# Early loading of two window-1 input weight blocks into memory idle during window 0, with a new key layout and relocated scratch areas

A Trainium2 kernel in raw Bass, reviewed for correctness before it was run.

## The reference

~~~python
import math
import jax, jax.numpy as jnp
from jax import lax
import numpy as np
D_MODEL = 1024
BATCH = 1
SEQ = 256
DEPTH = 2
N_MIXERS = 3
N_ATTN_LAYERS = len(range(0, DEPTH, N_MIXERS))
N_CONV_LAYERS = len(range(1, DEPTH, N_MIXERS))
N_SGU_LAYERS = len(range(2, DEPTH, N_MIXERS))
ATTN_HEADS = 8
ATTN_HEAD_DIM = D_MODEL // (2 * ATTN_HEADS)
Q_BLOCK = 128
REL_BUCKETS = 32
REL_MAX_DIST = 128
CONV_WIDTH = 3
SGU_CHUNK = 128
SGU_GROUPS = 8
SGU_GROUP_DIM = D_MODEL // SGU_GROUPS
PEER_HEADS = 8
PEER_NKEYS = 128
PEER_EXPERTS = PEER_NKEYS * PEER_NKEYS
PEER_KEY_DIM = 256
PEER_HALF = PEER_KEY_DIM // 2
PEER_TOPK = 16
PEER_TOKEN_BLOCK = 128
EPS = 1e-6
kernel_name = "hybrid_diffattn_shortconv_gmlp_peer"
F32 = jnp.float32
def rmsnorm(x, g):
    xf = x.astype(F32)
    y = xf * lax.rsqrt(jnp.mean(xf * xf, axis=-1, keepdims=True) + EPS)
    return (y * g.astype(F32)).astype(x.dtype)
def rel_bucket(dist):
    n = jnp.maximum(dist, 0)
    max_exact = REL_BUCKETS // 2
    nf = jnp.maximum(n, 1).astype(F32)
    large = max_exact + (jnp.log(nf / max_exact) / math.log(REL_MAX_DIST / max_exact)
                         * (REL_BUCKETS - max_exact)).astype(jnp.int32)
    large = jnp.minimum(large, REL_BUCKETS - 1)
    return jnp.where(n < max_exact, n, large)
def lambda_init_fn(layer_idx):
    return 0.8 - 0.6 * math.exp(-0.3 * layer_idx)
def diff_attention(h, w_qkv, q_gain, k_gain, lam_q1, lam_k1, lam_q2, lam_k2, sub_gain, w_o,
                   rel_bias, lam_init):
    B, S, D = h.shape
    H, DH = ATTN_HEADS, ATTN_HEAD_DIM
    qkv = h @ w_qkv
    q = rmsnorm(qkv[..., :D].reshape(B, S, H, 2, DH), q_gain)
    k = rmsnorm(qkv[..., D:2 * D].reshape(B, S, H, 2, DH), k_gain)
    v = qkv[..., 2 * D:].reshape(B, S, H, 2 * DH)
    lam = (jnp.exp(jnp.sum(lam_q1.astype(F32) * lam_k1.astype(F32)))
           - jnp.exp(jnp.sum(lam_q2.astype(F32) * lam_k2.astype(F32))) + lam_init)
    scale = DH ** -0.5
    pos = jnp.arange(S, dtype=jnp.int32)
    outs = []
    for blk in range(S // Q_BLOCK):
        start = blk * Q_BLOCK
        end = start + Q_BLOCK
        dist = pos[start:end, None] - pos[None, :end]
        bias = jnp.transpose(rel_bias[rel_bucket(dist)], (2, 0, 1)).astype(F32)
        logits = (jnp.einsum('bqhmd,bkhmd->bhmqk', q[:, start:end], k[:, :end]).astype(F32) * scale
                  + bias[None, :, None])
        logits = jnp.where(dist >= 0, logits, -jnp.inf)
        p = jax.nn.softmax(logits, axis=-1)
        attn = (p[:, :, 0] - lam * p[:, :, 1]).astype(v.dtype)
        outs.append(jnp.einsum('bhqk,bkhe->bqhe', attn, v[:, :end]))
    o = jnp.concatenate(outs, axis=1)
    o = rmsnorm(o, sub_gain) * (1.0 - lam_init)
    return o.reshape(B, S, D) @ w_o
def short_conv(h, w_in, conv_w, w_out):
    D = h.shape[-1]
    bcx = h @ w_in
    b_gate, c_gate, xin = bcx[..., :D], bcx[..., D:2 * D], bcx[..., 2 * D:]
    z = c_gate * xin
    zc = lax.conv_general_dilated(z, conv_w[:, None, :].astype(z.dtype), window_strides=(1,),
                                  padding=[(CONV_WIDTH - 1, 0)],
                                  dimension_numbers=('NWC', 'WIO', 'NWC'),
                                  feature_group_count=D)
    return (b_gate * zc) @ w_out
def spatial_gating_mlp(h, w_in, v_gain, w_s, b_s, w_out):
    B, S, D = h.shape
    z = jax.nn.gelu(h @ w_in)
    u, v = z[..., :D], rmsnorm(z[..., D:], v_gain)
    v = v.reshape(B, S // SGU_CHUNK, SGU_CHUNK, SGU_GROUPS, SGU_GROUP_DIM)
    mask = jnp.tril(jnp.ones((SGU_CHUNK, SGU_CHUNK), dtype=bool))
    w = jnp.where(mask[None], w_s, 0.0).astype(v.dtype)
    sv = (jnp.einsum('gts,bnsgc->bntgc', w, v)
          + jnp.transpose(b_s, (1, 0))[None, None, :, :, None])
    return (u * sv.reshape(B, S, D)) @ w_out
def peer_ffn(h, w_q, sub_keys, u_tab, v_tab):
    B, S, D = h.shape
    T = B * S
    xt = h.reshape(T, D)
    q = (xt @ w_q).reshape(T, PEER_HEADS, 2, PEER_HALF)
    s = jnp.einsum('thpd,hpkd->thpk', q, sub_keys).astype(F32)
    s_top, i_top = lax.top_k(s, PEER_TOPK)
    cand = (s_top[:, :, 0, :, None] + s_top[:, :, 1, None, :]).reshape(T, PEER_HEADS, -1)
    cand_idx = (i_top[:, :, 0, :, None] * PEER_NKEYS + i_top[:, :, 1, None, :]).reshape(T, PEER_HEADS, -1)
    best, pos = lax.top_k(cand, PEER_TOPK)
    idx = jnp.take_along_axis(cand_idx, pos, axis=-1)
    gates = jax.nn.softmax(best, axis=-1)
    def expert_block(args):
        xb, ib, gb = args
        act = jnp.einsum('chkd,cd->chk', u_tab[ib], xb)
        act = (jax.nn.gelu(act.astype(F32)) * gb).astype(xb.dtype)
        return jnp.einsum('chk,chkd->cd', act, v_tab[ib])
    nb = T // PEER_TOKEN_BLOCK
    out = lax.map(expert_block, (xt.reshape(nb, PEER_TOKEN_BLOCK, D),
                                 idx.reshape(nb, PEER_TOKEN_BLOCK, PEER_HEADS, PEER_TOPK),
                                 gates.reshape(nb, PEER_TOKEN_BLOCK, PEER_HEADS, PEER_TOPK)))
    return out.reshape(B, S, D)
def setup_inputs(seed: int = 0) -> dict:
    key = jax.random.key(seed)
    ks = iter(jax.random.split(key, 32))
    D = D_MODEL
    NA, NC, NS = N_ATTN_LAYERS, N_CONV_LAYERS, N_SGU_LAYERS
    DH = ATTN_HEAD_DIM
    def nrm(shape, scale):
        return jax.random.normal(next(ks), shape, F32) * scale
    return {
        "x": nrm((BATCH, SEQ, D), 1.0),
        "rel_bias": nrm((REL_BUCKETS, ATTN_HEADS), 0.5),
        "norm_mix": 1.0 + nrm((DEPTH, D), 0.02),
        "norm_ffn": 1.0 + nrm((DEPTH, D), 0.02),
        "attn_w_qkv": nrm((NA, D, 3 * D), D ** -0.5),
        "attn_q_gain": 1.0 + nrm((NA, DH), 0.02),
        "attn_k_gain": 1.0 + nrm((NA, DH), 0.02),
        "attn_lam_q1": nrm((NA, DH), 0.1),
        "attn_lam_k1": nrm((NA, DH), 0.1),
        "attn_lam_q2": nrm((NA, DH), 0.1),
        "attn_lam_k2": nrm((NA, DH), 0.1),
        "attn_sub_gain": 1.0 + nrm((NA, 2 * DH), 0.02),
        "attn_w_o": nrm((NA, D, D), D ** -0.5),
        "conv_w_in": nrm((NC, D, 3 * D), D ** -0.5),
        "conv_w": nrm((NC, CONV_WIDTH, D), CONV_WIDTH ** -0.5),
        "conv_w_out": nrm((NC, D, D), D ** -0.5),
        "sgu_w_in": nrm((NS, D, 2 * D), D ** -0.5),
        "sgu_v_gain": 1.0 + nrm((NS, D), 0.02),
        "sgu_w_s": nrm((NS, SGU_GROUPS, SGU_CHUNK, SGU_CHUNK), SGU_CHUNK ** -0.5),
        "sgu_b_s": 1.0 + nrm((NS, SGU_GROUPS, SGU_CHUNK), 0.02),
        "sgu_w_out": nrm((NS, D, D), D ** -0.5),
        "peer_w_q": nrm((DEPTH, D, PEER_HEADS * PEER_KEY_DIM), D ** -0.5),
        "peer_keys": nrm((DEPTH, PEER_HEADS, 2, PEER_NKEYS, PEER_HALF), PEER_HALF ** -0.5),
        "peer_u": nrm((DEPTH, PEER_EXPERTS, D), D ** -0.5),
        "peer_v": nrm((DEPTH, PEER_EXPERTS, D), 0.25),
    }
def reference(x, rel_bias, norm_mix, norm_ffn,
              attn_w_qkv, attn_q_gain, attn_k_gain, attn_lam_q1, attn_lam_k1, attn_lam_q2,
              attn_lam_k2, attn_sub_gain, attn_w_o,
              conv_w_in, conv_w, conv_w_out,
              sgu_w_in, sgu_v_gain, sgu_w_s, sgu_b_s, sgu_w_out,
              peer_w_q, peer_keys, peer_u, peer_v):
    h = x
    for i in range(DEPTH):
        m, j = i % N_MIXERS, i // N_MIXERS
        hn = rmsnorm(h, norm_mix[i])
        if m == 0:
            y = diff_attention(hn, attn_w_qkv[j], attn_q_gain[j], attn_k_gain[j],
                               attn_lam_q1[j], attn_lam_k1[j], attn_lam_q2[j], attn_lam_k2[j],
                               attn_sub_gain[j], attn_w_o[j], rel_bias, lambda_init_fn(i))
        elif m == 1:
            y = short_conv(hn, conv_w_in[j], conv_w[j], conv_w_out[j])
        else:
            y = spatial_gating_mlp(hn, sgu_w_in[j], sgu_v_gain[j], sgu_w_s[j], sgu_b_s[j],
                                   sgu_w_out[j])
        h = h + y
        h = h + peer_ffn(rmsnorm(h, norm_ffn[i]), peer_w_q[i], peer_keys[i], peer_u[i], peer_v[i])
    return h
_drawn_inputs = setup_inputs
def setup_inputs(seed=0):
    import zlib
    import numpy as np
    out = dict(_drawn_inputs(seed))
    spreads = {}
    factors = {'attn_lam_q2': 2.799, 'attn_lam_k2': 5.201, 'attn_lam_k1': 2.87}
    for name, (base, spread) in spreads.items():
        noise = np.random.default_rng([zlib.crc32(name.encode()), seed]).standard_normal(out[name].shape)
        drawn = base * np.exp(spread * noise) if base else spread * noise
        out[name] = __import__('jax').numpy.asarray(drawn.astype(out[name].dtype))
    for name, factor in factors.items():
        out[name] = (out[name] * factor).astype(out[name].dtype)
    return out
~~~

## The kernel before

This version passed the check below.

Parts that the change does not touch are left out, as marked.

~~~python
import math
from contextlib import ExitStack
import numpy as np
import concourse.bass as bass
from concourse import mybir
F32 = mybir.dt.float32
U32 = mybir.dt.uint32
ALU = mybir.AluOpType
ACT = mybir.ActivationFunctionType
AX = mybir.AxisListType
P = 128
D = 1024
SEQ = 256
DEPTH = 2
KT = D // P
HEADS = 8
DH = 64
BUCKETS = 32
MAX_DIST = 128
PH = 8
TOPK = 16
NKEYS = 128
EXPERTS = NKEYS * NKEYS
SLOTS = PH * TOPK
RING = 8
SPLIT = 2
WINDOWS = DEPTH * (SEQ // P)
ALL = WINDOWS * SLOTS
CHUNK = 512
EPS = 1e-6
LAM_INIT = 0.8 - 0.6 * math.exp(-0.3 * 0)
LOW = -3.0e38
MASKED = -1.0e30
# ... lines 34 to 41 left out
CONSTS = {}
# ... lines 43 to 45 left out
CONST_COLUMNS = sum(size for _, size in CONSTS.values())
# ... lines 47 to 49 left out
AT = (
# ... lines 51 to 63 left out
SECOND_HEAD = 0
FIRST_NORM = 8
LATE_RANK_PROJECT = {1: 0, 2: 25, 3: 50}
RANK_AT = {(1, 2): 133, (1, 3): 149}
HALF = KT // 2
RANK_PIECES = {(0, 1): 2, (0, 2): 2, (0, 3): 1, (1, 0): 2}
LATE_IN_PROJECT = {2: 9, 1: 17, 5: 33, 3: 41}
SHARED = {(1, "in", 0), (1, "in", 4), (1, "in", 5), (1, "out", 0), (1, "wq", 3),
          (3, "in", 2), (3, "in", 3), (3, "out", 0), (3, "out", 1), (3, "wq", 2), (3, "wq", 3)}
PARTS = 2
DEEP = KT // PARTS
WARM = 3
# ... lines 76 to 83 left out
class Pool:
    def __init__(self, banks, written, read):
        self.banks, self.written, self.read = banks, written, read
        self.number = {}
    def begin(self, key):
        self.number[key] = len(self.number)
    def bank(self, key):
        return self.banks[self.number[key] % 2]
    def read_sem(self, key):
# ... lines 93 to 103 left out
def build(nc, consts, x_rows, x_cols, bias_rows, ffn_rows, w_qkv, w_o, conv_w_in, conv_w_out, peer_w_q, peer_keys, peer_uv, out):
    with ExitStack() as ctx:
        def sb(name, shape, dt=F32):
            return ctx.enter_context(nc.sbuf_tensor(name, shape, dt))
        def psum(name):
            return ctx.enter_context(nc.psum_tensor(name, [P, 512], F32))
        def sem(name):
            return ctx.enter_context(nc.semaphore(name))
# ... lines 112 to 122 left out
        lam4 = of_const("lam").rearrange("p (i d) -> p i d", i=4)
        ring = sb("ring", [P, RING, 2 * D])
        stream = sb("stream", [P, KT * CHUNK])
        kept = sb("kept", [P, 2, KT * CHUNK])
        work = sb("work", [P, 5 * D])
        rows, scratch, kept_work = work[:, 0:3 * D], work[:, 3 * D:], work[:, D:]
        rows1 = sb("rows1", [P, 2 * D])
        spare = sb("spare", [P, KT * CHUNK])
        vrows = spare[:, 0:2 * D].rearrange("p (b d) -> p b d", b=2)
        bias = spare[:, 2 * D:].rearrange("p (h k) -> p h k", h=HEADS)
        kT = sb("kT", [P, HEADS * SEQ + 16])
        qTa = sb("qTa", [P, HEADS, P])
        yT = qTa
        xTm = rows1[:, D:2 * D].rearrange("p (k t) -> p k t", k=KT)
        ex = rows[:, D:3 * D].rearrange("p (i k) -> p i k", i=8)
        attn = scratch[:, 0:D].rearrange("p (i k) -> p i k", i=4)
        aT = scratch[:, D:2 * D].rearrange("p (b i q) -> p b i q", b=2, i=4)
        zT = kT[:, 0:KT * (SEQ + 2)].rearrange("p (c t) -> p c t", c=KT)
        kTh = kT[:, 0:HEADS * SEQ].rearrange("p (h t) -> p h t", h=HEADS)
        qT = sb("qT", [P, 4, P])
        keysT = sb("keysT", [P, 2 * PH, NKEYS])
        score = sb("score", [P, 2, 4, NKEYS])
        pick = sb("pick", [P, 4 * TOPK, TOPK])
        cand = pick[:, 0:2 * TOPK, :].rearrange("p (j a) c -> p j a c", j=2)
        top = sb("top", [P, 2 * PH, TOPK])
        top_i = sb("top_i", [P, 2 * PH, TOPK], U32)
        top_f = sb("top_f", [P, 2 * PH, TOPK])
        best = sb("best", [P, PH, TOPK])
# ... lines 151 to 179 left out
        pp, tt, ss, ff = pool_of("pp"), pool_of("tt"), pool_of("ss"), pool_of("ff", acc)
        x_in = [sem("x_in0"), sem("x_in1")]
        x_cols_in = [sem("x_cols_in0"), sem("x_cols_in1")]
        x_first_in = sem("x_first_in")
        const_in = sem("const_in")
        bias_in = sem("bias_in")
        gain_in = sem("gain_in")
        keys_in = sem("keys_in")
        w_in = {place: sem(f"w_in{place}") for place in range(2, 10)}
        w_first_in = [sem(f"w_first_in{i}") for i in range(4)]
        w_second_in = sem("w_second_in")
        warm_ready = sem("warm_ready")
        part_in = [sem(f"part_in{i}") for i in range(PARTS)]
        part_used = sem("part_used")
        v_first_used = sem("v_first_used")
        x_scaled = sem("x_scaled")
        mix_scaled = sem("mix_scaled")
        ffn_scaled = sem("ffn_scaled")
        h_ready = sem("h_ready")
# ... lines 199 to 222 left out
        out_done = sem("out_done")
        dve_step = sem("dve_step")
        out_dram = out.rearrange("a (b p) d -> (a b) p d", p=P)
        uv_dram = peer_uv.rearrange("l e d -> (l e) d")
        half_dram = peer_uv.rearrange("l e (s d) -> (l e s) d", s=2)
        in_dram = [w_qkv[0], conv_w_in[0]]
        out_w_dram = [w_o[0], conv_w_out[0]]
        STREAM = 0
        places = {STREAM: stream[:, :], 6: spare[:, :], 7: kept[:, 0, :], 8: kept[:, 1, :], 9: kept_work}
        for i in range(4):
            places[2 + i] = ring[:, 2 * i:2 * i + 2, :].rearrange("p r d -> p (r d)")
        loads = [(0, "in", 0, 4), (0, "in", 2, 5), (0, "in", 1, STREAM), (0, "in", 3, 3), (0, "in", 4, 2), (0, "in", 5, 7),
                 (0, "out", 0, 8), (0, "out", 1, STREAM), (0, "wq", 0, 5), (0, "wq", 1, STREAM)]
        loads += [(1, "in", 2, STREAM), (1, "in", 1, STREAM), (0, "wq", 2, STREAM), (1, "in", 3, STREAM), (0, "wq", 3, 7),
                  (1, "out", 1, STREAM), (1, "wq", 0, STREAM), (1, "wq", 1, STREAM), (1, "wq", 2, STREAM)]
        loads += [(2, "in", 2, 6), (2, "out", 0, 8), (2, "in", 4, STREAM), (2, "in", 3, 7), (2, "out", 1, 9), (2, "in", 5, STREAM), (2, "in", 0, STREAM),
                  (2, "in", 1, STREAM), (2, "wq", 0, STREAM), (2, "wq", 1, STREAM)]
        loads += [(3, "in", 4, STREAM), (2, "wq", 2, 6), (3, "in", 5, STREAM), (2, "wq", 3, 7), (3, "in", 0, STREAM), (3, "in", 1, STREAM),
                  (3, "wq", 0, STREAM), (3, "wq", 1, STREAM)]
        held_at = {}
        for place in places:
            for i, load in enumerate(load for load in loads if load[3] == place):
                held_at[load[:3]] = place, i
        def ring_at(s):
            return (2, 3, 6, 7, 4, 5, 0, 1)[s % RING]
        def slot(s):
            return ring[:, ring_at(s), :], uv_in[ring_at(s)], 16 * (s // RING + 1)
        def in_order(n):
            return sorted(range(6), key=lambda c: AT[n][f"in{c}"])
        def values_pool(n):
            return ss if n else ff
        def query_rows(n, c):
            if n == 0 and c < 3:
                return rows[:, 0:CHUNK] if c == 0 else rows[:, CHUNK:2 * CHUNK]
            return rows1[:, c % 2 * CHUNK:(c % 2 + 1) * CHUNK]
        def mixed_rows(n, c):
            if n == 0:
                return rows[:, c * CHUNK:(c + 1) * CHUNK] if c < 3 else rows1[:, 0:CHUNK]
            return rows1[:, c * CHUNK:(c + 1) * CHUNK]
        def held(n, what, c):
            return held_at[(n - 1 if (n, what, c) in SHARED else n, what, c)]
        def weights(n, what, c):
            place, before = held(n, what, c)
            return places[place].rearrange("p (k n) -> p k n", k=KT)
        def copied(eng, pool, *keys):
            for key in keys:
                eng.wait_ge(pool.read_sem(key), pool.times(key) + 1)
        def written(eng, pool, key):
            eng.wait_ge(pool.written_sem(key), pool.times(key) + 1)
        block = ctx.enter_context(nc.Block())
        @block.tensor
        def _(pe):
            def take(pool, key):
                pool.begin(key)
                if pool.times(key):
                    pe.wait_ge(pool.read_sem(key), pool.times(key))
                return pool.bank(key)
            def wait_weights(n, what, c, k):
                place, before = held(n, what, c)
                if place == STREAM:
                    if k % DEEP == 0:
                        pe.wait_ge(part_in[k // DEEP], 16 * (before + 1))
                elif (n, what, c) == (0, "in", 2):
                    if k == 0:
                        pe.wait_ge(w_second_in, 16)
                    elif k == HALF:
                        pe.wait_ge(w_in[place], 16)
                elif k == 0:
                    pe.wait_ge(w_in[place], 16 * (before + 1))
            def project_part(pool, n, what, c, src, ks, columns=slice(0, CHUNK), part=""):
                by_row = weights(n, what, c)
                width = columns.stop - columns.start
                key = (n, what + part, c)
                if ks[0] == 0:
                    take(pool, key)
                bank = pool.bank(key)
                for k in ks:
                    wait_weights(n, what, c, k)
                    mm = nc.tensor.matmul(bank[:, 0:width], src[:, k, :], by_row[:, k, columns], start=(k == 0), stop=(k == KT - 1))
                    if k == KT - 1:
                        mm.then_inc(pool.written_sem(key), 1)
                    elif k % DEEP == DEEP - 1 and held(n, what, c)[0] == STREAM:
                        mm.then_inc(part_used, 1)
            def project(pool, n, what, c, src, at, ks=range(KT)):
                for i, k in enumerate(ks):
                    yield at + i
                    project_part(pool, n, what, c, src, (k,))
            def transpose4(key, tiles):
                bank = take(tt, key)
                for j, tile in enumerate(tiles):
                    t = nc.tensor.transpose(bank[:, j * P:(j + 1) * P], tile, ident)
                t.then_inc(tt.written_sem(key), 1)
            def tiles(src, first, count=4):
                return [src[:, (first + j) * P:(first + j + 1) * P] for j in range(count)]
            def turn_qk(n, what, c):
                pe.wait_ge(q_normed if what == "q" else k_normed, 2 * n + c + 1)
                transpose4((n, what, c), tiles(mixed_rows(n, c if what == "q" else 2 + c), 0))
            def logits(n, pair):
                nk = (n + 1) * P
                for m in range(2):
                    key = (n, "logits", 2 * pair + m)
                    bank = take(ss, key)
                    for i in range(2):
                        mm = nc.tensor.matmul(bank[:, i * SEQ:i * SEQ + nk], qTa[m * DH:(m + 1) * DH, 2 * pair + i, :],
                                              kTh[m * DH:(m + 1) * DH, 2 * pair + i, 0:nk], start=True, stop=True)
                    mm.then_inc(ss.written_sem(key), 1)
            def turn_attention(n, c, kb):
                pe.wait_ge(attn_ready, 2 * n + c + 1)
                transpose4((n, "attn", 2 * c + kb), [attn[:, i, kb * P:(kb + 1) * P] for i in range(4)])
            def mix_values(n, c):
                copied(pe, tt, *((n, "attn", 2 * c + kb) for kb in range(n + 1)))
                for m in range(n + 1):
                    copied(pe, ff if m and c == 0 else pp, (m, "in", 4 + c))
                bank = take(values_pool(n), (n, "values", c))
                for i in range(4):
                    head = 4 * c + i
                    for kb in range(n + 1):
                        mm = nc.tensor.matmul(bank[:, i * P:(i + 1) * P], aT[:, kb, i, :],
                                              vrows[:, kb, head * P:(head + 1) * P], start=(kb == 0), stop=(kb == n))
                mm.then_inc(values_pool(n).written_sem((n, "values", c)), 1)
            def turn_y(n, c):
                pe.wait_ge(y_ready, 2 * n + c + 1)
                transpose4((n, "y", c), tiles(rows, 4 * c))
            def turn_h(n, what, c):
# ... lines 347 to 350 left out
                transpose4((n, what, c), tiles(h[:, n % 2, :], 4 * c))
            def turn_queries(n, c, part="", js=range(2)):
                copied(pe, pp, (n, "wq" + part, c))
                transpose4((n, "qt" + part, c), tiles(query_rows(n, c), 2 * js[0], 2 * len(js)))
            def score_keys(n, c, part="", js=range(2)):
                pe.wait_ge(keys_in, 16 * (n // 2 + 1))
                copied(pe, tt, (n, "qt" + part, c))
                key = (n, "score" + part, c)
                bank = take(ss, key)
                for j in range(2 * js[0], 2 * js[0] + 2 * len(js)):
                    mm = nc.tensor.matmul(bank[:, j * P:(j + 1) * P], qT[:, j, :], keysT[:, 4 * c + j, :], start=True, stop=True)
                mm.then_inc(ss.written_sem(key), 1)
            def front():
                low, high, every = range(4), range(4, KT), range(KT)
                pe.wait_ge(warm_ready, 1)
                for _ in range(WARM):
                    nc.tensor.matmul(acc[0][:, :], diag[:, 0, :], diag[:, 0:4, :].rearrange("p a t -> p (a t)"), start=True, stop=True)
                pe.wait_ge(const_in, 16)
                pe.wait_ge(x_scaled, 1)
                by_row = weights(0, "in", 0)
                bank = take(pp, (0, "in", 0))
                for k in every:
                    if k < 3:
                        pe.wait_ge(w_first_in[k], 16)
                    if k == 4:
                        pe.wait_ge(x_scaled, 2)
                        pe.wait_ge(w_first_in[3], 16)
                    if k == 6:
                        pe.wait_ge(w_in[4], 16)
                    mm = nc.tensor.matmul(bank[:, :], xT[:, k, :], by_row[:, k, :], start=(k == 0), stop=(k == KT - 1))
                mm.then_inc(pp.written_sem((0, "in", 0)), 1)
                project_part(pp, 0, "in", 2, xT, every)
                project_part(pp, 0, "in", 1, xT, every)
                turn_qk(0, "q", 0)
                turn_qk(0, "k", 0)
                project_part(pp, 0, "in", 3, xT, range(0, 3))
                copied(pe, tt, (0, "q", 0), (0, "k", 0))
                logits(0, 0)
                project_part(pp, 0, "in", 3, xT, range(3, 6))
                logits(0, 1)
                project_part(pp, 0, "in", 3, xT, range(6, KT))
                turn_qk(0, "q", 1)
                project_part(pp, 0, "in", 4, xT, every)
                turn_qk(0, "k", 1)
                project_part(pp, 0, "in", 5, xT, range(0, 2))
                copied(pe, tt, (0, "q", 1), (0, "k", 1))
                logits(0, 2)
# ... lines 398 to 509 left out
            def add_expert(s):
# ... lines 511 to 517 left out
                for half in range(2):
# ... lines 519 to 522 left out
                    if s == ALL - 1 and half == 0:
                        mm.then_inc(v_first_used, 1)
                mm.then_inc(v_used, 1)
            front()
            sides = begun(late(1), late_input(2), turn_late("q", 0), late_input(1), turn_late("k", 0), attention(0), late(2),
# ... lines 528 to 538 left out
        def _(sp):
            def matrix_of(n, what, c):
                return {"in": in_dram[n // 2], "out": out_w_dram[n // 2], "wq": peer_w_q[n // 2]}[what][c]
            def last_reader(n, what, c):
# ... lines 543 to 545 left out
            def load_first():
                place, columns = places[held(0, "in", 0)[0]], matrix_of(0, "in", 0)
                sp.dma_start(xT[:, 0:4, :].rearrange("p k t -> p (k t)"), x_cols[0][:, 0:4 * P]).then_inc(x_first_in, 16)
                for k in range(2):
                    sp.dma_start(place[:, k * CHUNK:(k + 1) * CHUNK], columns[:, k * CHUNK:(k + 1) * CHUNK]).then_inc(w_first_in[k], 16)
                sp.dma_start(xT[:, 4:KT, :].rearrange("p k t -> p (k t)"), x_cols[0][:, 4 * P:]).then_inc(x_cols_in[0], 16)
                sp.dma_start(place[:, 2 * CHUNK:4 * CHUNK], columns[:, 2 * CHUNK:4 * CHUNK]).then_inc(w_first_in[2], 16)
                sp.dma_start(place[:, 4 * CHUNK:6 * CHUNK], columns[:, 4 * CHUNK:6 * CHUNK]).then_inc(w_first_in[3], 16)
                sp.dma_start(place[:, 6 * CHUNK:], columns[:, 6 * CHUNK:]).then_inc(w_in[4], 16)
                place, columns = places[held(0, "in", 2)[0]], matrix_of(0, "in", 2)
                sp.dma_start(place[:, 0:4 * CHUNK], columns[:, 0:4 * CHUNK]).then_inc(w_second_in, 16)
                sp.dma_start(place[:, 4 * CHUNK:], columns[:, 4 * CHUNK:]).then_inc(w_in[5], 16)
            def load_stream(n, what, c, before, previous):
                size = DEEP * CHUNK
                for part in range(PARTS):
                    if previous is not None and part < PARTS - 1:
                        sp.wait_ge(part_used, (PARTS - 1) * (before - 1) + part + 1)
                    elif previous is not None:
                        written(sp, pp, last_reader(*previous))
                    sp.dma_start(stream[:, part * size:(part + 1) * size],
                                 matrix_of(n, what, c)[:, part * size:(part + 1) * size]).then_inc(part_in[part], 16)
            load_first()
            previous = {}
            for n, what, c, place in loads:
                if place == STREAM:
                    load_stream(n, what, c, held(n, what, c)[1], previous.get(place))
                elif (n, what, c) not in ((0, "in", 0), (0, "in", 2)):
                    if place in previous:
                        written(sp, pp, last_reader(*previous[place]))
                    elif place == 6:
                        sp.wait_ge(logit_max, 4)
                        written(sp, values_pool(1), (1, "values", 1))
                    elif place == 9:
                        sp.wait_ge(y_ready, 4)
                    sp.dma_start(places[place], matrix_of(n, what, c)).then_inc(w_in[place], 16)
                previous[place] = n, what, c
            for b in range(2):
                for c in range(2 - b):
                    sp.wait_ge(h_finished, 2 * (2 + b) + c + 1)
                    sp.dma_start(out_dram[b][:, c * CHUNK:(c + 1) * CHUNK], h[:, b, c * CHUNK:(c + 1) * CHUNK]).then_inc(out_done, 16)
            sp.wait_ge(out_done, 64)
        @block.gpsimd
        def _(pool):
            for n in range(WINDOWS):
                for k in range(SLOTS):
                    s = n * SLOTS + k
                    if s == 0:
                        pool.wait_ge(idx_ready, 1)
                    elif s == TOPK // 2:
                        pool.wait_ge(idx_ready, 2)
                    elif k % TOPK == 0:
                        pool.wait_ge(idx_ready, s // TOPK + 2)
                    if s < RING:
# ... lines 599 to 620 left out
        def _(act):
            def copy(pool, key, dst, scale=1.0):
                written(act, pool, key)
                width = 1
# ... lines 625 to 627 left out
                if len(dst.shape) == 3:
                    src = src.rearrange("p (a c) -> p a c", a=dst.shape[1])
                nc.scalar.activation(dst, src, ACT.Copy, scale=scale).then_inc(pool.read_sem(key), 1)
            def copy_scaled(key, dst, columns):
                written(act, tt, key)
                for j in range(4):
                    ins = nc.scalar.activation(dst[:, j, :], tt.bank(key)[:, j * P:(j + 1) * P], ACT.Copy, scale=columns[:, j:j + 1])
                ins.then_inc(tt.read_sem(key), 1)
            def copy_in(pool, n, c):
                if n < 2:
                    dst = mixed_rows(n, c) if c < 4 else vrows[:, n, (c - 4) * CHUNK:(c - 3) * CHUNK]
                else:
                    dst = rows[:, c % 2 * CHUNK:(c % 2 + 1) * CHUNK]
                act.wait_ge(mix_scaled, n + 1)
                copy(pool, (n, "in", c), dst, scale_mix[:, n:n + 1])
            def copy_qk(n, what, c):
                if what == "q":
                    copy(tt, (n, "q", c), qTa[:, 4 * c:4 * c + 4, :], gains[:, 0:1])
                else:
                    copy(tt, (n, "k", c), kTh[:, 4 * c:4 * c + 4, n * P:(n + 1) * P], qk_gain[:, 1:2])
            def exponentials(n, c, first, count):
                nk = (n + 1) * P
                at = c * P if n == 0 else 0
                act.wait_ge(logit_max, 2 * n + c + 1)
                for i in range(first, first + count):
                    nc.scalar.activation(ex[:, i, at:at + nk], ex[:, i, at:at + nk], ACT.Exp, bias=mx[:, c, i:i + 1],
                                         accum_out=sums[:, c, i:i + 1]).then_inc(exps, 1)
            def copy_attention(n, c, kb):
                copy(tt, (n, "attn", 2 * c + kb), aT[:, kb, :, :])
            def copy_values(n, c):
                copy(values_pool(n), (n, "values", c), rows[:, c * CHUNK:(c + 1) * CHUNK])
            def copy_y(n, c):
                copy(tt, (n, "y", c), yT[:, 4 * c:4 * c + 4, :], gains[:, 1:2])
            def copy_f(n, c):
                if n and c == 0:
                    written(act, pp, (n - 1, "wq", 3))
                first = n // 2 * KT + 4 * c
                copy_scaled((n, "f", c), xT[:, 4 * c:4 * c + 4, :], gain_ffn[:, first:first + 4])
            def copy_queries(n, c, part="", js=range(2)):
                act.wait_ge(ffn_scaled, n + 1)
                dst = query_rows(n, c)[:, 256 * js[0]:256 * js[0] + 256 * len(js)]
                copy(pp, (n, "wq" + part, c), dst, scale_ffn[:, n:n + 1])
            def copy_turned(n, c, part="", js=range(2)):
                copy(tt, (n, "qt" + part, c), qT[:, 2 * js[0]:2 * js[0] + 2 * len(js), :])
            def copy_scores(n, c, part="", js=range(2)):
                if 4 * n + c >= 2:
                    act.wait_ge(score_used, 4 * n + c - 1)
# ... lines 675 to 677 left out
                src = ss.bank(key)[:, first * P:last * P].rearrange("p (a c) -> p a c", c=P)
                nc.scalar.activation(score[:, c % 2, first:last, :], src, ACT.Copy).then_inc(ss.read_sem(key), 1)
            def exponential_gates(n, c, js=range(2)):
                act.wait_ge(best_ready, PH * n + 2 * c + js[-1] + 1)
                nc.scalar.activation(best_e[:, js[0]:js[-1] + 1, :], best_e[:, js[0]:js[-1] + 1, :], ACT.Exp).then_inc(best_exp, len(js))
            def front():
                act.dma_start(const[:, :], consts).then_inc(const_in, 16)
# ... lines 685 to 818 left out
            act.wait_ge(h_finished, 8)
            act.dma_start(out_dram[1][:, CHUNK:2 * CHUNK], h[:, 1, CHUNK:2 * CHUNK]).then_inc(out_done, 16)
        @block.vector
        def _(dve):
            done = [0]
            def link(ins):
                done[0] += 1
                ins.then_inc(dve_step, 1)
                dve.wait_ge(dve_step, done[0])
            def rsqrt_of_mean(count, dim, y):
                v, t = stat[:, 0:count] if count > 1 else total[:, :], root_t[:, 0:count]
                link(nc.vector.tensor_scalar(v, v, 1.0 / dim, EPS, ALU.mult, ALU.add))
                link(nc.vector.tensor_scalar(y.bitcast(U32), v.bitcast(U32), 1, None, ALU.logical_shift_right))
                link(nc.vector.tensor_scalar(y.bitcast(U32), y.bitcast(U32), -1.0, float(0x5F3759DF), ALU.mult, ALU.add))
                link(nc.vector.tensor_scalar(v, v, -0.5, None, ALU.mult))
                for _ in range(3):
                    if count == 1:
                        link(nc.vector.scalar_tensor_tensor(out=t, in0=v, scalar=y, in1=y, op0=ALU.mult, op1=ALU.mult))
                    else:
                        link(nc.vector.tensor_tensor(t, v, y, ALU.mult))
                        link(nc.vector.tensor_tensor(t, t, y, ALU.mult))
                    link(nc.vector.scalar_tensor_tensor(out=y, in0=t, scalar=1.5, in1=y, op0=ALU.add, op1=ALU.mult))
            def sum_squares(b, squares=qTa[:, :, :].rearrange("p k t -> p (k t)")):
                link(nc.vector.tensor_tensor_reduce(squares, h[:, b, :], h[:, b, :], 1.0, 0.0, ALU.mult, ALU.add, total[:, :]))
            def square_groups(src3, count, dim, sq):
                sq = sq.rearrange("p (c d) -> p c d", d=dim)
                link(nc.vector.tensor_tensor(sq, src3, src3, ALU.mult))
                link(nc.vector.tensor_reduce(stat[:, 0:count], sq, AX.X, ALU.add))
            def scale_for_mixer(n):
                if n < 2:
                    sum_squares(n, scratch[:, 0:D])
                else:
                    sum_squares(n % 2)
                yield
                rsqrt_of_mean(1, D, scale_mix[:, n:n + 1])
                dve.sem_inc(mix_scaled, 1)
            def scale_columns(dst, b, first, last):
                gain = gain_mix[:, first:last].unsqueeze(2).to_broadcast([P, last - first, P])
                link(nc.vector.tensor_tensor(dst[:, first:last, :], dst[:, first:last, :], gain, ALU.mult))
                dve.sem_inc(x_scaled, 1)
            def prepare_gains():
                link(nc.vector.tensor_scalar(gains[:, 0:1], qk_gain[:, 0:1], DH ** -0.5, None, ALU.mult))
                link(nc.vector.tensor_scalar(gains[:, 1:2], sub_gain, 1.0 - LAM_INIT, None, ALU.mult))
                dve.sem_inc(gains_made, 1)
                for i in range(2):
                    pair = lam4[:, 2 * i, :]
                    link(nc.vector.tensor_tensor(pair, pair, lam4[:, 2 * i + 1, :], ALU.mult))
                    link(nc.vector.tensor_reduce(lam_s[:, i:i + 1], pair, AX.X, ALU.add))
                    dve.sem_inc(lam_sum, 1)
            def prepare_lambda():
                dve.wait_ge(lam_exp, 1)
                link(nc.vector.tensor_tensor(neg_lam[:, :], lam_s[:, 1:2], lam_s[:, 0:1], ALU.subtract))
                link(nc.vector.tensor_scalar(neg_lam[:, :], neg_lam[:, :], -LAM_INIT, None, ALU.add))
            def norm_qk(pool, n, c):
                copied(dve, pool, (n, "in", c))
                src = mixed_rows(n, c).rearrange("p (c d) -> p c d", d=DH)
                if (n, c) == (1, 3):
                    written(dve, tt, (1, "attn", 1))
                square_groups(src, 8, DH, scratch[:, 0:CHUNK])
                yield
                rsqrt_of_mean(8, DH, root[:, 0:8])
                yield
                link(nc.vector.tensor_tensor(src, src, root[:, 0:8].unsqueeze(2).to_broadcast([P, 8, DH]), ALU.mult))
                dve.sem_inc(q_normed if c < 2 else k_normed, 1)
            def add_bias(n, bank_no):
                nk = (n + 1) * P
                first_key = SEQ - nk
                key = (n, "logits", bank_no)
                pair, m = divmod(bank_no, 2)
                c = pair // 2
                at = c * P if n == 0 else 0
                written(dve, ss, key)
                src = ss.bank(key)[:, :].rearrange("p (i k) -> p i k", i=2)[:, :, 0:nk]
                row = 4 * (pair % 2) + m
                link(nc.vector.tensor_tensor(ex[:, row:row + 3:2, at:at + nk], src,
                                             bias[:, 2 * pair:2 * pair + 2, first_key:first_key + nk], ALU.add))
                dve.sem_inc(ss.read_sem(key), 1)
            def negative_max(n, c):
                nk = (n + 1) * P
                at = c * P if n == 0 else 0
                link(nc.vector.tensor_reduce(mx[:, c, :], ex[:, :, at:at + nk], AX.X, ALU.max))
                link(nc.vector.tensor_scalar(mx[:, c, :], mx[:, c, :], -1.0, None, ALU.mult))
                dve.sem_inc(logit_max, 1)
            def difference(n, c):
                nk = (n + 1) * P
                at = c * P if n == 0 else 0
                dve.wait_ge(exps, 8 * (2 * n + c + 1))
                link(nc.vector.reciprocal(sums[:, c, :], sums[:, c, :]))
# ... lines 907 to 919 left out
            def norm_values(n, c):
                copied(dve, values_pool(n), (n, "values", c))
                o3 = rows[:, c * CHUNK:(c + 1) * CHUNK].rearrange("p (h d) -> p h d", h=4)
                if n:
                    written(dve, tt, (n, "attn", 2 * c + 1))
                square_groups(o3, 4, P, scratch[:, D + CHUNK:2 * D] if n == 0 else scratch[:, 0:CHUNK])
                yield
                rsqrt_of_mean(4, P, root[:, 0:4])
                yield
                link(nc.vector.tensor_tensor(o3, o3, root[:, 0:4].unsqueeze(2).to_broadcast([P, 4, P]), ALU.mult))
                dve.sem_inc(y_ready, 1)
            def add_output(n, c):
                key = (n, "out", c)
                written(dve, pp, key)
                hh = h[:, n % 2, c * CHUNK:(c + 1) * CHUNK]
                link(nc.vector.tensor_tensor(hh, hh, pp.bank(key)[:, :], ALU.add))
                dve.sem_inc(pp.read_sem(key), 1)
                dve.sem_inc(h_ready, 1)
            def scale_for_experts(n):
                sum_squares(n % 2)
                yield
                rsqrt_of_mean(1, D, scale_ffn[:, n:n + 1])
                dve.sem_inc(ffn_scaled, 1)
            def expert_rows(n):
                dve.wait_ge(gain_in, 16 * (n + 1))
                link(nc.vector.scalar_tensor_tensor(out=xf[:, n % 2, :], in0=h[:, n % 2, :], scalar=scale_ffn[:, n:n + 1],
                                                    in1=xf[:, n % 2, :], op0=ALU.mult, op1=ALU.mult))
            def top8(values, tops, indices):
                for v, t in zip(values, tops):
# ... lines 949 to 954 left out
            def top16(values, tops, indices):
# ... lines 956 to 961 left out
                yield from top8(values, [t[:, 8:16] for t in tops], [i[:, 8:16] for i in indices])
            def ranked(n, c, part="", js=range(2)):
                copied(dve, ss, (n, "score" + part, c))
                j0, j1 = js[0], js[-1] + 1
# ... lines 966 to 1204 left out
            def dot(s):
                row, landed, count = slot(s)
                dve.wait_ge(landed, count)
                nc.vector.tensor_tensor_reduce(row[:, 0:D], row[:, 0:D], xf[:, s // SLOTS % 2, :], 1.0, 0.0, ALU.mult, ALU.add,
                                               dots[:, s % RING:s % RING + 1]).then_inc(dot_done, 1)
# ... lines 1210 to 1219 left out
def in_chunks(matrix):
    layers, _, columns = matrix.shape
    return matrix.reshape(layers, KT, P, columns // CHUNK, CHUNK).transpose(0, 3, 2, 1, 4).reshape(
        layers, columns // CHUNK, P, KT * CHUNK)
def in_columns(rows):
    return rows.reshape(-1, rows.shape[-1] // P, P).transpose(2, 0, 1).reshape(P, -1)
def laid_out(inputs):
# ... lines 1227 to 1229 left out
    parts = dict(ident=np.eye(P, dtype=np.float32), iota=np.tile(np.arange(TOPK, dtype=np.float32), (P, 1)),
# ... lines 1231 to 1233 left out
                 lam=np.tile(np.concatenate([inputs[f"attn_lam_{name}"][0] for name in ("q1", "k1", "q2", "k2")]), (P, 1)))
# ... lines 1235 to 1242 left out
def kernel(**inputs):
# ... lines 1244 to 1247 left out
    for name, a in laid_out({name: np.asarray(a) for name, a in inputs.items()}).items():
        a = np.ascontiguousarray(a)
        arrays[f"in_{name}_dram"] = a
        args.append(nc.dram_tensor(f"in_{name}_dram", a.shape, mybir.dt.from_np(a.dtype), kind="ExternalInput").ap())
    out = nc.dram_tensor("out_0_dram", (1, SEQ, D), F32, kind="ExternalOutput").ap()
# ... lines 1253 to 1256 left out
~~~

## The change

The change takes the window-1 "in" 2 and "in" 1 weight blocks out of the `stream` buffer, so that they arrive before the expert phase of window 0 needs the stream for other blocks. One block is scattered over five idle regions (`qTa`, the second half of `kT`, most of `rows1`, a quarter of `vrows`) under a new place `HOLES`. The other goes to place 9, `kept_work`. The transposed keys are regrouped by window so that the second half of `kT` is contiguous and free. Temporary squares move to the expert ring and to `rows[:, 0:CHUNK]` so that they stay off the newly occupied memory.

~~~diff
--- before.py
+++ after.py
@@ -137,9 +137,9 @@
         ex = rows[:, D:3 * D].rearrange("p (i k) -> p i k", i=8)
         attn = scratch[:, 0:D].rearrange("p (i k) -> p i k", i=4)
         aT = scratch[:, D:2 * D].rearrange("p (b i q) -> p b i q", b=2, i=4)
         zT = kT[:, 0:KT * (SEQ + 2)].rearrange("p (c t) -> p c t", c=KT)
-        kTh = kT[:, 0:HEADS * SEQ].rearrange("p (h t) -> p h t", h=HEADS)
+        kTh = kT[:, 0:HEADS * SEQ].rearrange("p (b h t) -> p b h t", b=2, h=HEADS)
         qT = sb("qT", [P, 4, P])
         keysT = sb("keysT", [P, 2 * PH, NKEYS])
         score = sb("score", [P, 2, 4, NKEYS])
         pick = sb("pick", [P, 4 * TOPK, TOPK])
@@ -185,8 +185,9 @@
         bias_in = sem("bias_in")
         gain_in = sem("gain_in")
         keys_in = sem("keys_in")
         w_in = {place: sem(f"w_in{place}") for place in range(2, 10)}
+        holes_in = sem("holes_in")
         w_first_in = [sem(f"w_first_in{i}") for i in range(4)]
         w_second_in = sem("w_second_in")
         warm_ready = sem("warm_ready")
         part_in = [sem(f"part_in{i}") for i in range(PARTS)]
@@ -228,20 +229,25 @@
         in_dram = [w_qkv[0], conv_w_in[0]]
         out_w_dram = [w_o[0], conv_w_out[0]]
         STREAM = 0
         places = {STREAM: stream[:, :], 6: spare[:, :], 7: kept[:, 0, :], 8: kept[:, 1, :], 9: kept_work}
+        HOLES = 11
+        later_keys = kT[:, HEADS * P:HEADS * SEQ]
+        holes = [(yT[:, 0:4, :].rearrange("p k t -> p (k t)"), 0, 1), (yT[:, 4:KT, :].rearrange("p k t -> p (k t)"), 1, 1),
+                 (later_keys, 2, 2), (rows1[:, CHUNK:4 * CHUNK], 4, 3), (vrows[:, 1, CHUNK:2 * CHUNK], 7, 1)]
+        scattered = {HOLES: [part[:, i * CHUNK:(i + 1) * CHUNK] for part, _, count in holes for i in range(count)]}
         for i in range(4):
             places[2 + i] = ring[:, 2 * i:2 * i + 2, :].rearrange("p r d -> p (r d)")
         loads = [(0, "in", 0, 4), (0, "in", 2, 5), (0, "in", 1, STREAM), (0, "in", 3, 3), (0, "in", 4, 2), (0, "in", 5, 7),
-                 (0, "out", 0, 8), (0, "out", 1, STREAM), (0, "wq", 0, 5), (0, "wq", 1, STREAM)]
-        loads += [(1, "in", 2, STREAM), (1, "in", 1, STREAM), (0, "wq", 2, STREAM), (1, "in", 3, STREAM), (0, "wq", 3, 7),
+                 (0, "out", 0, 8), (0, "out", 1, STREAM), (0, "wq", 0, 5), (1, "in", 2, HOLES), (1, "in", 1, 9), (0, "wq", 1, STREAM)]
+        loads += [(0, "wq", 2, STREAM), (1, "in", 3, STREAM), (0, "wq", 3, 7),
                   (1, "out", 1, STREAM), (1, "wq", 0, STREAM), (1, "wq", 1, STREAM), (1, "wq", 2, STREAM)]
         loads += [(2, "in", 2, 6), (2, "out", 0, 8), (2, "in", 4, STREAM), (2, "in", 3, 7), (2, "out", 1, 9), (2, "in", 5, STREAM), (2, "in", 0, STREAM),
                   (2, "in", 1, STREAM), (2, "wq", 0, STREAM), (2, "wq", 1, STREAM)]
         loads += [(3, "in", 4, STREAM), (2, "wq", 2, 6), (3, "in", 5, STREAM), (2, "wq", 3, 7), (3, "in", 0, STREAM), (3, "in", 1, STREAM),
                   (3, "wq", 0, STREAM), (3, "wq", 1, STREAM)]
         held_at = {}
-        for place in places:
+        for place in (*places, HOLES):
             for i, load in enumerate(load for load in loads if load[3] == place):
                 held_at[load[:3]] = place, i
         def ring_at(s):
             return (2, 3, 6, 7, 4, 5, 0, 1)[s % RING]
@@ -260,11 +266,13 @@
                 return rows[:, c * CHUNK:(c + 1) * CHUNK] if c < 3 else rows1[:, 0:CHUNK]
             return rows1[:, c * CHUNK:(c + 1) * CHUNK]
         def held(n, what, c):
             return held_at[(n - 1 if (n, what, c) in SHARED else n, what, c)]
-        def weights(n, what, c):
+        def weights(n, what, c, k):
             place, before = held(n, what, c)
-            return places[place].rearrange("p (k n) -> p k n", k=KT)
+            if place in scattered:
+                return scattered[place][k]
+            return places[place][:, k * CHUNK:(k + 1) * CHUNK]
         def copied(eng, pool, *keys):
             for key in keys:
                 eng.wait_ge(pool.read_sem(key), pool.times(key) + 1)
         def written(eng, pool, key):
@@ -281,25 +289,27 @@
                 place, before = held(n, what, c)
                 if place == STREAM:
                     if k % DEEP == 0:
                         pe.wait_ge(part_in[k // DEEP], 16 * (before + 1))
+                elif place == HOLES:
+                    if k == 0:
+                        pe.wait_ge(holes_in, 16 * len(holes))
                 elif (n, what, c) == (0, "in", 2):
                     if k == 0:
                         pe.wait_ge(w_second_in, 16)
                     elif k == HALF:
                         pe.wait_ge(w_in[place], 16)
                 elif k == 0:
                     pe.wait_ge(w_in[place], 16 * (before + 1))
             def project_part(pool, n, what, c, src, ks, columns=slice(0, CHUNK), part=""):
-                by_row = weights(n, what, c)
                 width = columns.stop - columns.start
                 key = (n, what + part, c)
                 if ks[0] == 0:
                     take(pool, key)
                 bank = pool.bank(key)
                 for k in ks:
                     wait_weights(n, what, c, k)
-                    mm = nc.tensor.matmul(bank[:, 0:width], src[:, k, :], by_row[:, k, columns], start=(k == 0), stop=(k == KT - 1))
+                    mm = nc.tensor.matmul(bank[:, 0:width], src[:, k, :], weights(n, what, c, k)[:, columns], start=(k == 0), stop=(k == KT - 1))
                     if k == KT - 1:
                         mm.then_inc(pool.written_sem(key), 1)
                     elif k % DEEP == DEEP - 1 and held(n, what, c)[0] == STREAM:
                         mm.then_inc(part_used, 1)
@@ -322,10 +332,11 @@
                 for m in range(2):
                     key = (n, "logits", 2 * pair + m)
                     bank = take(ss, key)
                     for i in range(2):
-                        mm = nc.tensor.matmul(bank[:, i * SEQ:i * SEQ + nk], qTa[m * DH:(m + 1) * DH, 2 * pair + i, :],
-                                              kTh[m * DH:(m + 1) * DH, 2 * pair + i, 0:nk], start=True, stop=True)
+                        mm = nc.tensor.matmul(bank[:, i * SEQ:i * SEQ + nk].rearrange("p (b t) -> p b t", t=P),
+                                              qTa[m * DH:(m + 1) * DH, 2 * pair + i, :],
+                                              kTh[m * DH:(m + 1) * DH, 0:n + 1, 2 * pair + i, :], start=True, stop=True)
                     mm.then_inc(ss.written_sem(key), 1)
             def turn_attention(n, c, kb):
                 pe.wait_ge(attn_ready, 2 * n + c + 1)
                 transpose4((n, "attn", 2 * c + kb), [attn[:, i, kb * P:(kb + 1) * P] for i in range(4)])
@@ -366,9 +377,8 @@
                 for _ in range(WARM):
                     nc.tensor.matmul(acc[0][:, :], diag[:, 0, :], diag[:, 0:4, :].rearrange("p a t -> p (a t)"), start=True, stop=True)
                 pe.wait_ge(const_in, 16)
                 pe.wait_ge(x_scaled, 1)
-                by_row = weights(0, "in", 0)
                 bank = take(pp, (0, "in", 0))
                 for k in every:
                     if k < 3:
                         pe.wait_ge(w_first_in[k], 16)
@@ -376,9 +386,9 @@
                         pe.wait_ge(x_scaled, 2)
                         pe.wait_ge(w_first_in[3], 16)
                     if k == 6:
                         pe.wait_ge(w_in[4], 16)
-                    mm = nc.tensor.matmul(bank[:, :], xT[:, k, :], by_row[:, k, :], start=(k == 0), stop=(k == KT - 1))
+                    mm = nc.tensor.matmul(bank[:, :], xT[:, k, :], weights(0, "in", 0, k), start=(k == 0), stop=(k == KT - 1))
                 mm.then_inc(pp.written_sem((0, "in", 0)), 1)
                 project_part(pp, 0, "in", 2, xT, every)
                 project_part(pp, 0, "in", 1, xT, every)
                 turn_qk(0, "q", 0)
@@ -563,22 +573,30 @@
                     elif previous is not None:
                         written(sp, pp, last_reader(*previous))
                     sp.dma_start(stream[:, part * size:(part + 1) * size],
                                  matrix_of(n, what, c)[:, part * size:(part + 1) * size]).then_inc(part_in[part], 16)
+            def load_holes(parts, columns):
+                for part, k, count in parts:
+                    sp.dma_start(part, columns[:, k * CHUNK:(k + count) * CHUNK]).then_inc(holes_in, 16)
             load_first()
             previous = {}
             for n, what, c, place in loads:
                 if place == STREAM:
                     load_stream(n, what, c, held(n, what, c)[1], previous.get(place))
+                elif place == HOLES:
+                    load_holes(holes[2:], matrix_of(n, what, c))
                 elif (n, what, c) not in ((0, "in", 0), (0, "in", 2)):
-                    if place in previous:
+                    if place == 9:
+                        sp.wait_ge(y_ready, 2 if n == 1 else 4)
+                    elif place in previous:
                         written(sp, pp, last_reader(*previous[place]))
                     elif place == 6:
                         sp.wait_ge(logit_max, 4)
                         written(sp, values_pool(1), (1, "values", 1))
-                    elif place == 9:
-                        sp.wait_ge(y_ready, 4)
                     sp.dma_start(places[place], matrix_of(n, what, c)).then_inc(w_in[place], 16)
+                if (n, what, c) == (0, "wq", 1):
+                    written(sp, pp, (0, "out", 1))
+                    load_holes(holes[0:2], matrix_of(1, "in", 2))
                 previous[place] = n, what, c
             for b in range(2):
                 for c in range(2 - b):
                     sp.wait_ge(h_finished, 2 * (2 + b) + c + 1)
@@ -643,9 +661,9 @@
             def copy_qk(n, what, c):
                 if what == "q":
                     copy(tt, (n, "q", c), qTa[:, 4 * c:4 * c + 4, :], gains[:, 0:1])
                 else:
-                    copy(tt, (n, "k", c), kTh[:, 4 * c:4 * c + 4, n * P:(n + 1) * P], qk_gain[:, 1:2])
+                    copy(tt, (n, "k", c), kTh[:, n, 4 * c:4 * c + 4, :], qk_gain[:, 1:2])
             def exponentials(n, c, first, count):
                 nk = (n + 1) * P
                 at = c * P if n == 0 else 0
                 act.wait_ge(logit_max, 2 * n + c + 1)
@@ -837,17 +855,18 @@
                     else:
                         link(nc.vector.tensor_tensor(t, v, y, ALU.mult))
                         link(nc.vector.tensor_tensor(t, t, y, ALU.mult))
                     link(nc.vector.scalar_tensor_tensor(out=y, in0=t, scalar=1.5, in1=y, op0=ALU.add, op1=ALU.mult))
+            first_junk = ring[:, 2, 0:D]
             def sum_squares(b, squares=qTa[:, :, :].rearrange("p k t -> p (k t)")):
                 link(nc.vector.tensor_tensor_reduce(squares, h[:, b, :], h[:, b, :], 1.0, 0.0, ALU.mult, ALU.add, total[:, :]))
             def square_groups(src3, count, dim, sq):
                 sq = sq.rearrange("p (c d) -> p c d", d=dim)
                 link(nc.vector.tensor_tensor(sq, src3, src3, ALU.mult))
                 link(nc.vector.tensor_reduce(stat[:, 0:count], sq, AX.X, ALU.add))
             def scale_for_mixer(n):
                 if n < 2:
-                    sum_squares(n, scratch[:, 0:D])
+                    sum_squares(n, first_junk)
                 else:
                     sum_squares(n % 2)
                 yield
                 rsqrt_of_mean(1, D, scale_mix[:, n:n + 1])
@@ -873,9 +892,9 @@
                 copied(dve, pool, (n, "in", c))
                 src = mixed_rows(n, c).rearrange("p (c d) -> p c d", d=DH)
                 if (n, c) == (1, 3):
                     written(dve, tt, (1, "attn", 1))
-                square_groups(src, 8, DH, scratch[:, 0:CHUNK])
+                square_groups(src, 8, DH, rows[:, 0:CHUNK] if n == 1 and c < 3 else scratch[:, 0:CHUNK])
                 yield
                 rsqrt_of_mean(8, DH, root[:, 0:8])
                 yield
                 link(nc.vector.tensor_tensor(src, src, root[:, 0:8].unsqueeze(2).to_broadcast([P, 8, DH]), ALU.mult))
@@ -887,8 +906,10 @@
                 pair, m = divmod(bank_no, 2)
                 c = pair // 2
                 at = c * P if n == 0 else 0
                 written(dve, ss, key)
+                if (n, bank_no) == (1, 0):
+                    written(dve, pp, (1, "in", 1))
                 src = ss.bank(key)[:, :].rearrange("p (i k) -> p i k", i=2)[:, :, 0:nk]
                 row = 4 * (pair % 2) + m
                 link(nc.vector.tensor_tensor(ex[:, row:row + 3:2, at:at + nk], src,
                                              bias[:, 2 * pair:2 * pair + 2, first_key:first_key + nk], ALU.add))
@@ -935,9 +956,12 @@
                 link(nc.vector.tensor_tensor(hh, hh, pp.bank(key)[:, :], ALU.add))
                 dve.sem_inc(pp.read_sem(key), 1)
                 dve.sem_inc(h_ready, 1)
             def scale_for_experts(n):
-                sum_squares(n % 2)
+                if n == 0:
+                    sum_squares(0, first_junk)
+                else:
+                    sum_squares(n % 2)
                 yield
                 rsqrt_of_mean(1, D, scale_ffn[:, n:n + 1])
                 dve.sem_inc(ffn_scaled, 1)
             def expert_rows(n):
~~~

## The check

The check is the build for the chip, then a run in the instruction-level simulator with its race detector on. The run must end, and the outputs must be finite and agree with the reference within bounds. The ways it can end:

A. it passes
B. a data race: two accesses to the same memory (SBUF, PSUM or DRAM) that nothing orders, a PSUM bank conflict among them
C. a semaphore race: a wait that different increments can meet, or an increment or clear that is not ordered with a wait and can change what the wait sees
D. deadlock or hang: instructions wait on each other for ever, whether the build finds the cycle, the simulator stops, or the run times out
E. NaN or inf turns up in an output or on the way
F. wrong values: finite, but they differ from the reference by more than the check allows
G. a read of memory that was never written or still holds another tile's data, or an access out of bounds
H. the build refuses the kernel: no space, an operand or instruction that the hardware rules do not allow, or a check of the builder such as low-precision accumulation
I. the chip stops the program with an error

## The review, before the run

**Key layout.** `kTh` becomes `p (b h t)` with t = 128. The writer `kTh[:, n, 4 * c:4 * c + 4, :]` keeps shape [P, 4, P]. The reader takes `0:n + 1` blocks, and the output is split to match. Each matmul writes at most 256 columns within one bank. Safe.

**HOLES shapes and counts.** The parts cover 1+1+2+3+1 = 8 chunks, in k order 0, 1, 2, 4, 7. Five DMAs of 16 give 80, and PE waits `16 * len(holes)` = 80 once, at k = 0. The wait asks for the full total, so no partial sum can satisfy it.

**HOLES lifetimes.**
- `yT` is loaded after `written(sp, pp, (0, "out", 1))`, its last window-0 reader. The window-0 expert sum of squares no longer writes it.
- The upper half of `kT` is next written by `copy_qk(1, "k", c)`. For c = 0 that depends on the very projection that reads the hole.
- `rows1[:, CHUNK:4 * CHUNK]` is next written by `copy_in` for window 1 or by `query_rows(0, 3)`. `LATE_IN_PROJECT` puts "in" 2 at 9, before "in" 1 at 17, "in" 3 at 41 and wq 3 at 50.
- `vrows[:, 1, CHUNK:]` waits for "in" 5 at 33.

**Stream counts.** Two entries leave the list, and the remaining stream order matches PE order. `before` is recomputed through `held_at`, and `part_used` is raised only for blocks held in STREAM. Safe.

**Place 9.** The load waits `y_ready` 2, when `ex`, `attn` and `aT` of window 0 are finished. `add_bias(1, 0)` now waits `written(dve, pp, (1, "in", 1))` before it rewrites `ex`. The second load waits `y_ready` 4, and PE expects 16 and then 32. Safe.

**`rows[:, 0:CHUNK]` as squares for window 1.** It shares memory with `query_rows(0, 0)` and the window-0 y rows. It is safe if `norm_qk(1, 0)` follows `ranked(0, 0)` on VectorE. That order lies in omitted code, so some doubt remains.

**`first_junk = ring[:, 2, 0:D]`.** This deserves the least trust.
- Place 3 is `ring[:, 2:4, :]`, so `first_junk` is exactly chunks k = 0 and 1 of place 3. The load list puts `(0, "in", 3, 3)` there.
- In the SP loop, place 3 is not in `previous` and is neither 6 nor 9. Its `dma_start` is therefore issued with no wait. Nothing earlier on SP waits either: `load_first` has no wait, and the first `load_stream` has `previous` None.
- `scale_for_mixer(0)` takes the `n < 2` branch and calls `sum_squares(0, first_junk)`. This writes 1024 fp32 columns of ring row 2 on every partition.
- No semaphore runs from that VectorE instruction to the SP queue, so it cannot be ordered before the DMA.
- An order the other way would not help. `copy_in(pp, 0, 0)` waits `mix_scaled` 1. The `pp` pool alternates between two banks, so "in" 1, its third user, needs that copy. PE reaches "in" 3 only after "in" 1. The squares are thus always written before PE reads place 3, and if the DMA had already landed they would overwrite a quarter of the weights.
- The likely timing is that the DMA lands last and the values come out right, but the two writes remain unordered. The old target, `scratch[:, 0:D]`, received no DMA at that time.

`scale_for_mixer(1)` has the same exposure if it runs before "in" 3 is projected. `scale_for_experts(0)` is sound: it follows the output projection, and the gather into ring row 2 waits `idx_ready`.

**Deadlock.** SP waits for "out" 1 before loading the `yT` holes, and PE needs those only at slot 9, after "out" 1. `add_bias(1, 0)` waits for a projection that does not depend on it. No cycle found.

**Build and numerics.** No arithmetic changes. Access patterns stay within three dimensions, and matmul operands share partition starts.

A 0.09, B 0.80, C 0.02, D 0.03, E 0.01, F 0.03, G 0.01, H 0.01, I 0.00

Forecast: B

## The result

The version failed with a data race.

~~~text
RaceCondition: Single-core race (core 0)
WRITE(ring) without proper synchronization with prior op WRITE(ring) that updates w_in3 to 16, but this WRITE only waited on w_in3 >= 0. The prior op is SDMA packets on HWDGE queue of SP (qSPDynamicHW) engines 0,1,2,3,4,5,6,7,8,9,10,11,12,13,14,15 (#11 on engine 0).
Prior Instruction I-2684 :  SP DMACopy out=[dt.float32@ring_set+4096:[[16384, 128], [1, 4096]]] in=[dt.float32@in_w_qkv_dram_set+1572864:[[4096, 128], [1, 4096]]] queue=qSPDynamicHW mode=Copy oob_is_err=True cce_op=AluOpType.bypass single_packet=False ant_dge_precooked=True  update:S[w_in3]+=16
Current Instruction I-8904 : DVE TENSOR_TENSOR_REDUCE wait:S[x_in0]>=16 out=[dt.float32@ring_set+4096:[[16384, 128], [1, 1024]], dt.float32@total_set:[[1, 128], [1, 1]]] in=[dt.float32@h_set:[[2048, 128], [1, 1024]], dt.float32@h_set:[[2048, 128], [1, 1024]], 0, 1] isa_opcode=174 verify=True op_name=TENSOR_TENSOR_REDUCE rd1_en=True subdim=0 shape=CustomDveShape.TTSS imm2=0.0 row=1 perf_max=0 stateful=False 
~~~

## The repair

A later version passed the same check. Against the failing version:

~~~diff
--- before.py
+++ after.py
@@ -859,19 +859,19 @@
             first_junk = ring[:, 2, 0:D]
             def sum_squares(b, squares=qTa[:, :, :].rearrange("p k t -> p (k t)")):
                 link(nc.vector.tensor_tensor_reduce(squares, h[:, b, :], h[:, b, :], 1.0, 0.0, ALU.mult, ALU.add, total[:, :]))
             def square_groups(src3, count, dim, sq):
                 sq = sq.rearrange("p (c d) -> p c d", d=dim)
                 link(nc.vector.tensor_tensor(sq, src3, src3, ALU.mult))
                 link(nc.vector.tensor_reduce(stat[:, 0:count], sq, AX.X, ALU.add))
             def scale_for_mixer(n):
                 if n < 2:
-                    sum_squares(n, first_junk)
+                    sum_squares(n, first_junk if n else scratch[:, 0:D])
                 else:
                     sum_squares(n % 2)
                 yield
                 rsqrt_of_mean(1, D, scale_mix[:, n:n + 1])
                 dve.sem_inc(mix_scaled, 1)
             def scale_columns(dst, b, first, last):
                 gain = gain_mix[:, first:last].unsqueeze(2).to_broadcast([P, last - first, P])
                 link(nc.vector.tensor_tensor(dst[:, first:last, :], dst[:, first:last, :], gain, ALU.mult))
                 dve.sem_inc(x_scaled, 1)
~~~

## Why

**The two writes.** The message's DVE instruction writes `ring_set+4096:[[16384, 128], [1, 1024]]`. `ring` has `RING` × 2·D = 8 × 2048 = 16384 columns per partition. Offset 4096 is therefore row 2, and 1024 columns are its first half. That is `first_junk = ring[:, 2, 0:D]`.

The other write is an SP DMA of 4096 columns from the same offset, signalled by `w_in3`. Place 3 is `ring[:, 2:4, :]`, which is exactly those 4096 columns. The source offset 1572864 is 3 × 128 × 4096, so it is block 3 of `w_qkv`: the entry `(0, "in", 3, 3)`.

The DVE input is `h_set` at offset 0, so b = 0. Both `scale_for_mixer(0)` and `scale_for_experts(0)` make such a call. The wait `x_in0>=16` points to the first, and the repair decides it. Only `scale_for_mixer(0)` changed, and the check then passed.

**Why nothing orders them.**
- On SP, `load_first` contains no wait. `load_stream` for `(0, "in", 1, STREAM)` has `previous` None and does not wait either.
- Place 3 is not 9, not yet in `previous`, and not 6. Its `dma_start` is issued with no wait.
- That is the twelfth DMA that the printed SP code issues: nine in `load_first`, two stream parts, then this one. It agrees with `#11` if the count starts at zero.
- The DVE instruction waits only for `x_in0`. It never waits for `w_in3`, which the tool reports as `only waited on w_in3 >= 0`.

**What could go wrong in the data.** The 1024 columns are chunks k = 0 and 1 of eight. `copy_in(pp, 0, 0)` waits for `mix_scaled` 1, which follows the squares. The projection of "in" 3 comes behind that copy through the reuse of the `pp` banks. The squares are thus always written before PE reads place 3. If the DMA lands first, a quarter of that weight block is squares; if it lands last, the weights are right.

**The repair.** One line matters: `sum_squares(n, first_junk if n else scratch[:, 0:D])`. For n = 0 the squares return to `scratch[:, 0:D]`, the target used by the version that passed before the change.

The new DMA into that memory is place 9, `work[:, D:]`, and it waits for `y_ready` 2. VectorE raises `y_ready` after the value norms of window 0. Those depend on `copy_in`, hence on `mix_scaled` 1, hence on the finished squares. The overlap is gone, so this is a cure and does not merely silence the check.

The cases n = 1 and `scale_for_experts(0)` still use `first_junk`. They pass, so in this run they are ordered against the weights and the gathers in that row. The `HOLES` loads, the key layout, the squares in `rows[:, 0:CHUNK]` and the wait in `add_bias` are untouched and have nothing to do with the fault.

**Not settled.** The message names the DMA as the prior op. No comparison of outputs is printed, so whether the values would have been wrong is not known. The lines that place `scale_for_mixer(1)` are left out above.

## On a chip

Yes, it could do harm: the Trainium skill's big-picture page calls unsynchronised access to the same memory a real hazard, and here a DMA queue and VectorE write the same bytes with no semaphore between them. By the code, if the DMA lands first, the squares stay in two of eight weight chunks and the half of the window-0 key projection that "in" 3 computes is silently wrong; if it lands last, the result is right. Which happens on a chip is not run.

## The review in hindsight

The review was right, in letter and in place. The deciding step was to translate `first_junk` into place coordinates, "exactly chunks k = 0 and 1 of place 3", and then to walk the SP loop and find that this load is issued with no wait. It also asked whether an order the other way would help, which rules out a harmless reading.

One sentence goes beyond the evidence: "The likely timing is that the DMA lands last and the values come out right". No line of code fixes that order, and the tool's message names the DMA's write as the prior op.

The two doubts it kept open, `scale_for_mixer(1)` on ring row 2 and the squares in `rows[:, 0:CHUNK]`, were closed only by the later pass, in which both remain. The lines that would have closed them by reading are left out above.

## What to carry to other kernels

When a throwaway output is moved to other memory, treat it as a real write. List every DMA that targets the new bytes under any other name, here `ring` rows also reached as `places[2 + i]`, and find the wait between the two. Check its direction too: here a wait of VectorE for the weight load would have ordered the writes and left squares in the weights.
If one helper serves several trips, check each trip by itself. The same scratch row was ordered for n = 1 and raced for n = 0, where the first weight loads are issued with no wait at all.
